# A change to a kernel

A Trainium2 kernel in raw Bass. Each change is traced through the code before it is run; then its result is given, and at the end why.

## The inputs

From the reference program:

~~~python
D_MODEL = 1024
BATCH = 1
SEQ = 256
DEPTH = 1
N_MIXERS = 4
HEAD_DIM = 64
N_Q_HEADS = D_MODEL // HEAD_DIM
N_KV_HEADS = 4
GQA_GROUP = N_Q_HEADS // N_KV_HEADS
ATTN_Q_DIM = N_Q_HEADS * HEAD_DIM
ATTN_KV_DIM = N_KV_HEADS * HEAD_DIM
ATTN_IN_DIM = ATTN_Q_DIM + 2 * ATTN_KV_DIM
SWA_WINDOW = 128
SWA_BLOCK = 128
MOBA_BLOCK = 256
MOBA_TOP_K = 3
MOBA_Q_CHUNK = 64
GLA_HEADS = 4
GLA_KEY_DIM = D_MODEL // (2 * GLA_HEADS)
GLA_VAL_DIM = D_MODEL // GLA_HEADS
GLA_GATE_RANK = 16
GLA_GATE_TEMP = 16.0
GLA_IN_DIM = 2 * GLA_HEADS * GLA_KEY_DIM + 2 * GLA_HEADS * GLA_VAL_DIM + GLA_GATE_RANK
HGRN_EXPAND = 128
HGRN_HEADS = D_MODEL // HGRN_EXPAND
HGRN_KEY_DIM = HGRN_EXPAND
HGRN_VAL_DIM = D_MODEL // HGRN_HEADS
HGRN_IN_DIM = 4 * D_MODEL
LIN_CHUNK = 64
D_FF = ((8 * D_MODEL + 3 * 256 - 1) // (3 * 256)) * 256
RMS_EPS = 1e-6
DEPTH_2 = 2
N_EVEN = (DEPTH_2 + 1) // 2
N_ODD = DEPTH_2 // 2
A_WIDTH = D_MODEL // 2
A_HEADS = 4
A_HEAD_DIM = A_WIDTH // A_HEADS
C_NOPE = 64
def setup_inputs(seed=0):
    out = dict(first_inputs(seed))
    for name, value in second_inputs(seed + 1).items():
        if name != "x":
            out[name + "_2"] = value
    return out
def setup_inputs(seed=0):
    import zlib
    import numpy as np
    out = dict(_drawn_inputs(seed))
    spreads = {}
    factors = {'norm_mix': 3.932,
     'norm_ffn': 3.049,
     'ab_norm_2': 3.131,
     'ab_head_g_2': 8.0,
     'ab_v_g_2': 6.694,
     'ab_bs_2': 6.406,
     'c_norm_2': 8.0,
     'c_q_g_2': 8.0,
     'c_kv_g_2': 8.0,
     'ffn_norm_2': 2.67,
     'final_norm_2': 2.84}
    for name, (base, spread) in spreads.items():
        noise = np.random.default_rng([zlib.crc32(name.encode()), seed]).standard_normal(out[name].shape)
        drawn = base * np.exp(spread * noise) if base else spread * noise
        out[name] = __import__('jax').numpy.asarray(drawn.astype(out[name].dtype))
    for name, factor in factors.items():
        out[name] = (out[name] * factor).astype(out[name].dtype)
    return out
~~~

## The kernel

This version passes the check below. Parts that the changes do not touch are left out, as marked.

~~~python
import math
from contextlib import ExitStack
import concourse.bass as bass
from concourse import mybir
F32 = mybir.dt.float32
F32R = mybir.dt.float32r
I32 = mybir.dt.int32
ALU = mybir.AluOpType
ACT = mybir.ActivationFunctionType
AX = mybir.AxisListType.X
P = 128
SEQ = 256
NT = SEQ // P
DM = 1024
KT = DM // P
# ... lines 16 to 21 left out
CW = 256
N1 = FF1 // CW
N2 = FF2 // CW
AH, AD = 4, 128
AW = AH * AD
# ... lines 27 to 37 left out
class Chunk:
    def __init__(self, index, slot, use, prev, shape):
        self.index, self.slot, self.use, self.prev, self.shape = index, slot, use, prev, shape
def weight_schedule():
# ... lines 42 to 45 left out
    sched = {}
    def add(phase, shape, slot=None):
        if slot is None:
# ... lines 49 to 55 left out
    for _ in range(6):
        add("swa_in", (KT, CW))
# ... lines 58 to 60 left out
    add("ffn1", (KT, CW), up)
    add("ffn1", (KT, CW), spare)
    for _ in range(N1 - 2):
        add("ffn1", (KT, CW), gate)
        add("ffn1", (2, DM), down)
        add("ffn1", (KT, CW), up)
    add("ffn1", (KT, CW), gate)
    add("ffn1", (KT, CW), up)
# ... lines 69 to 72 left out
    for i in range(13):
        add("ab_in", (KT, 16 if i == 2 else CW))
    for _ in range(4):
        add("ab_out", (2, DM))
    def squared_relu(phase):
        add(phase, (KT, CW))
        add(phase, (KT, CW))
        for _ in range(N2 - 2):
            add(phase, (2, DM))
            add(phase, (KT, CW))
# ... lines 83 to 85 left out
    for n in (CW, CW, CW):
        add("c_in", (KT, n))
# ... lines 88 to 91 left out
    for _ in range(4):
        add("c_out", (2, DM))
    squared_relu("ffn2b")
    return sched, count[0]
def build(nc, t_in, out):
    sched, n_chunks = weight_schedule()
    order = [c for phase in sched.values() for c in phase]
    ctx = ExitStack()
    with ctx:
# ... lines 101 to 110 left out
        xT_hi = sb("xT_hi", [P, NT, KT, P], F32R)
        xT_lo = sb("xT_lo", [P, NT, KT, P], F32R)
# ... lines 113 to 118 left out
        sel = sb("sel", [AH, AH, P])
        one = sb("one", [AH, 1])
# ... lines 121 to 168 left out
        ab_v1 = take(P, NT, AH, AD + 1)
        ab_u = take(P, BG, SEQ)
        ab_vb = take(P, NT, BG * P)
        ab_sig = take(P, AH, SEQ)
        ab_e = take(P, 2, 2, SWA_COLS)
        num_at = used[0]
        ab_num = take(P, 2, AH, NT, AD + 1)
# ... lines 176 to 179 left out
        ab_t = take(P, NT, 4, AH)
        ab_em = take(P, 2, NT, AH)
        ab_rd = take(P, 2, AH, NT)
        ab_dd = take(P, 2, AH, NT)
        used[0] = num_at
        g_raw = take(16, SEQ)
        g_w = take(AH, 2, SEQ)
        g_B = take(AH, 2, SEQ)
        g_M = take(AH, 2, SEQ)
        g4 = x_norm[0:AH, 0, :].rearrange("p (k t) -> p k t", k=4)
        g_am = x_norm[0:AH, 1, :].rearrange("p (k t) -> p k t", k=4)
        g_nM = x_norm[0:AH, 0, 0:2 * SEQ].rearrange("p (d t) -> p d t", d=2)
# ... lines 192 to 211 left out
        S = {n: ctx.enter_context(nc.semaphore(n)) for n in (
            "hi_done lo_done mm_done acc_done x0_loaded x1_loaded sinks_loaded small_loaded ws_loaded pos_loaded "
            "gain_loaded cgain_loaded consts_ready dist_step "
            "resid_ready ssq_ready rstd_step rstd_ready xn_ready t_psum xTh_ready xTl_ready "
# ... lines 216 to 227 left out
        ).split()}
# ... lines 229 to 234 left out
        phase_of_norm = {1: "swa_out", 2: "ffn1", 4: "ab_out", 5: "ffn2a", 6: "c_out", 7: "ffn2b"}
# ... lines 236 to 252 left out
        def _(sp):
            sp.dma_start(x_res[:, 0], t_in["x"][0, 0:P]).then_inc(S["x0_loaded"], 16)
            def load(ch, src, it=0, stride=0):
                if ch.prev is not None:
# ... lines 257 to 288 left out
            for a, ch in zip(at, sched["ab_in"]):
# ... lines 290 to 314 left out
            for i, ch in enumerate(sched["c_out"]):
# ... lines 316 to 326 left out
        def _(pool):
# ... lines 328 to 343 left out
            pool.affine_select(out=sel[:], in_=sel[:], compare_op=ALU.not_equal, fill=1.0, base=0,
                               pattern=[[-1, AH], [0, P]], channel_multiplier=1).then_inc(S["consts_ready"], 1)
# ... lines 346 to 366 left out
                                         pattern=[[sign, P]], channel_multiplier=-sign)
                ins.then_inc(S["dist_step"], 1)
            norm((0, 0), (0, 1))
            next_gain(0)
            norm((1, 0), (1, 1))
            next_gain(1)
            norm((2, 0), (3, 0), (2, 1), (3, 1))
            next_gain(2)
            next_gain(3)
            pool.memset(ab_pad[:, :, 0:2], 0.0)
            pool.memset(ab_pad[:, :, 2 + SEQ:PADW], 0.0)
            pool.memset(ab_v1[:, :, :, AD:AD + 1], 1.0).then_inc(S["pads_ready"], 1)
            def masks(h):
                pool.wait_ge(S["e_exp"], 4 * (h + 1))
                for d, at, sign in ((0, 0, 1), (0, 2 * P, 1), (1, 0, -1), (1, 2 * P, -1)):
                    e = ab_e[:, h % 2, d, at:at + P]
                    last = pool.affine_select(out=e, in_=e, compare_op=ALU.is_ge, fill=0.0, base=0,
                                              pattern=[[sign, P]], channel_multiplier=-sign)
                    last.then_inc(S["e_ready"], 1)
            def group_rstd(sumsq, ready, count=1, at=slice(0, 8)):
                pool.wait_ge(S[sumsq], count)
                step(pool.tensor_scalar(ab_ms[:, at], ab_ss[:, at], 1.0 / P, EPS, ALU.mult, ALU.add))
                pool.tensor_tensor(ab_rs[:, at], ab_ms[:, at], minus_half[:, at], ALU.pow).then_inc(S[ready], 1)
            group_rstd("vb_sumsq", "vb_rstd")
            for h in range(AH):
                masks(h)
            pool.wait_ge(S["vn_ready"], 1)
            for p in range(2):
                group_rstd("h_sumsq", "h_rstd", p + 1, slice(4 * p, 4 * p + 4))
            norm((4, 0), (4, 1))
            next_gain(4)
            pool.dma_start(c_gain[:, 0:QL], t_in["c_q_g_2"].broadcast_to([P, QL])).then_inc(S["cgain_loaded"], 16)
            pool.dma_start(c_gain[:, QL:QL + KVL], t_in["c_kv_g_2"].broadcast_to([P, KVL])).then_inc(S["cgain_loaded"], 16)
            norm((5, 0), (5, 1))
            next_gain(5)
            for t in range(NT):
                pool.wait_ge(S["c_ssq"], 2 * t + 2)
                for j, n in ((0, QL), (1, KVL)):
                    step(pool.tensor_scalar(c_ms[:, t, j:j + 1], c_ss[:, t, j:j + 1], 1.0 / n, EPS, ALU.mult, ALU.add))
                pool.tensor_tensor(c_rs[:, t], c_ms[:, t], minus_half[:, 0:2], ALU.pow).then_inc(S["c_rstd"], 1)
            norm((6, 0), (6, 1))
            norm((7, 0), (7, 1))
        @block.scalar
        def _(act):
            chain = [0]
            def step(ins):
                chain[0] += 1
                ins.then_inc(S["act_chain"], 1)
                act.wait_ge(S["act_chain"], chain[0])
            split = [0]
            def high(ch, it=0, stride=0):
                act.wait_ge(loaded[ch.slot], 16 * (ch.use + 1) + it * (16 if stride else 0))
                if ch.prev is not None:
                    act.wait_ge(S["mm_done"], ch.prev + 1 + it * stride)
                act.activation(view(w_hi, ch), view(w_raw, ch), ACT.Copy).then_inc(S["hi_done"], 1)
            def high_half(ch, half):
                if half == 0:
                    act.wait_ge(loaded[ch.slot], 16 * (ch.use + 1))
                    act.wait_ge(S["mm_done"], ch.prev + 1)
                ins = act.activation(view(w_hi, ch)[:, half], view(w_raw, ch)[:, half], ACT.Copy)
                if half:
                    ins.then_inc(S["hi_done"], 1)
            def high_upto(index):
                while split[0] < min(index, n_chunks):
                    high(order[split[0]])
                    split[0] += 1
# ... lines 433 to 461 left out
            def enter(use, n, early, then):
                sum_squares(n, 0)
                sum_squares(n, 1, (0,))
                transposed_high(use, 0)
                sum_squares(n, 1, (1,))
                high_upto(early)
                transposed_high(use, 1)
                high_upto(then)
# ... lines 470 to 472 left out
            high_upto(1)
            transposed_high(0, 0)
            high_upto(2)
            transposed_high(0, 1)
            high_upto(SLOTS)
            act.wait_ge(S["mm_done"], c[0].index + 1)
            act.activation(swa_v.rearrange("p a b -> p (a b)"), bank[5][:], ACT.Copy).then_inc(S["swa_v_ready"], 1)
            high_upto(c[1].index + 1 + SLOTS)
# ... lines 481 to 507 left out
            high_upto(c[2].index + 1 + SLOTS)
# ... lines 509 to 511 left out
            high_upto(c[3].index + 1 + SLOTS)
            swa_probabilities(1)
            high_upto(c[4].index + 1 + SLOTS)
            queries(3)
            swa_transposed(1)
            high_upto(c[5].index + 1 + SLOTS)
            swa_probabilities(2)
            swa_transposed(2)
            high_upto(o[0].index + 1 + SLOTS)
            swa_probabilities(3)
            high_upto(o[1].index + 1 + SLOTS)
# ... lines 523 to 535 left out
                act.activation(ff_hi[0][:], bank[2][:].rearrange("p (a b) -> p a b", a=2), ACT.Copy).then_inc(S[ready], 1)
            silu_gate(c[0], 0)
            high_upto(c[3].index + 1)
            first_hidden_high("ff1_t", 1, "ff1_hi")
            high_upto(c[4].index + 1)
            silu_gate(c[2], 1)
            high(c[5])
            high(c[6])
            hidden_high(1)
            high(c[7])
            with act.Fori(0, N1 - 4) as it:
                silu_gate(c[5], 2, it)
                high(c[8], it, 3)
                high(c[9], it, 3)
                hidden_high(2, it)
                high(c[10], it, 3)
            silu_gate(c[-7], N1 - 2)
            high(c[-4])
            hidden_high(N1 - 2)
            for ch in c[-3:]:
                high(ch)
# ... lines 557 to 566 stand in the diff
            c = sched["ab_in"]
            high_upto(c[2].index + 1)
            transposed_high(2, 1)
            high_upto(c[0].index + SLOTS)
            for i in range(2):
                ch = c[i]
                act.wait_ge(S["mm_done"], ch.index + 1)
                for t in range(NT):
                    last = act.activation(ab_v1[:, t, 2 * i:2 * i + 2, 0:AD],
                                          bank[AB_BANK[i]][:, t * 256:t * 256 + 256].rearrange("p (a b) -> p a b", a=2), ACT.Copy)
                last.then_inc(S["v1_ready"], 1)
                high_upto(ch.index + 1 + SLOTS)
            act.wait_ge(S["small_loaded"], 64)
            act.wait_ge(S["mm_done"], c[2].index + 1)
            act.activation(g_raw, bank[0][0:16, 0:SEQ], ACT.Identity, bias=gate_b[:]).then_inc(S["g_raw_ready"], 1)
            act.wait_ge(S["g_raw_ready"], 1)
            for k in range(4):
                act.dma_start(g4[:, k, :], g_raw[4 * k:4 * k + 4, :]).then_inc(S["g4_loaded"], 16)
            act.wait_ge(S["pads_ready"], 1)
            act.wait_ge(S["params_ready"], 1)
            high_upto(c[2].index + 1 + SLOTS)
            def pairs(i):
                return bank[AB_BANK[i]][:].rearrange("p (a b) -> p a b", a=2)
            for i in range(4):
# ... lines 591 to 597 left out
                high_upto(ch.index + 1 + SLOTS)
# ... lines 599 to 602 left out
            for i in range(2):
# ... lines 604 to 606 left out
                high_upto(ch.index + 1 + SLOTS)
# ... lines 608 to 642 left out
            high_upto(c[9].index + 1 + SLOTS)
            numerators(1)
            decay_weights(3)
            high_upto(c[10].index + 1 + SLOTS)
# ... lines 647 to 652 left out
            high_upto(c[11].index + 1 + SLOTS)
            full_high(4)
            full_high(5)
            high_upto(c[12].index + 1 + SLOTS)
# ... lines 657 to 659 left out
            high_upto(o[0].index + 1 + SLOTS)
            high_upto(o[1].index + 1 + SLOTS)
# ... lines 662 to 668 left out
            def squared_relu(f, after):
# ... lines 670 to 673 left out
                high_upto(c[4].index + 1)
                relu_square(f, c[1], 1, 1)
                high_upto(c[5].index + 1)
# ... lines 677 to 687 left out
                split[0] = c[-3].index + 1
                high_upto(c[-2].index + 1)
                relu_square(f, c[-5], N2 - 2, 0)
                high_upto(c[-1].index + 2)
                relu_square(f, c[-3], N2 - 1, 1)
                high_upto(c[-1].index + 1 + after)
# ... lines 694 to 719 left out
            def keys_values(i):
                act.wait_ge(S["mm_done"], sched["c_ukv"][i].index + 1)
                for n in range(2):
                    for src, dst in kv_parts(i, n, 0):
                        last = act.activation(dst, src, ACT.Copy)
# ... lines 725 to 727 left out
            high_upto(c[0].index + 1 + SLOTS)
            high_upto(c[1].index + 1 + SLOTS)
# ... lines 730 to 733 left out
            high_upto(c[2].index + 1 + SLOTS)
            queries(2)
            latents_high(1)
            high_upto(q[0].index + 1 + SLOTS)
            keys_values(0)
            keys_values(1)
            def mla_probabilities(h):
                act.wait_ge(S["c_nmax"], h + 1)
                for t in range(NT):
                    act.activation(c_p[:, h % 2, t], bank[2 + h % 2][:, t * SEQ:(t + 1) * SEQ], ACT.Exp, scale=CD ** -0.5,
                                   bias=c_nm[:, h, t:t + 1], accum_out=c_sum[:, t, h:h + 1]).then_inc(S["c_probs"], 1)
            def output_high(half):
                for t in range(NT):
                    act.wait_ge(S["t_psum"], 4 * 5 + 2 * half + t + 1)
                    act.activation(xT_hi[:, t, 4 * half:4 * half + 4, :].rearrange("p k c -> p (k c)"),
                                   bank[2 * half + t][:], ACT.Copy).then_inc(S["xTh_ready"], 1)
            def mla_transposed_p(h):
                act.wait_ge(S["c_pt_psum"], h + 1)
                act.activation(c_pT[:, h % 2].rearrange("p a b -> p (a b)"), bank[4 + h % 2][:], ACT.Copy).then_inc(S["c_pt_ready"], 1)
            for h in range(CH + 1):
                if h < CH:
                    mla_probabilities(h)
                if h == CH:
# ... lines 757 to 767 stand in the diff
            enter(6, 6, 0, c[3].index + 1)
            squared_relu(1, 0)
            sum_squares(7, 0)
            sum_squares(7, 1)
        @block.vector
        def _(dve):
            chain = [0]
            def step(ins):
                chain[0] += 1
                ins.then_inc(S["dve_chain"], 1)
                dve.wait_ge(S["dve_chain"], chain[0])
            split = [0]
            def low(ch, it=0, stride=0):
                dve.wait_ge(S["hi_done"], ch.index + 1 + it * stride)
                dve.tensor_tensor(view(w_lo, ch), view(w_raw, ch), view(w_hi, ch).bitcast(F32),
                                  ALU.subtract).then_inc(S["lo_done"], 1)
            def low_half(ch, half):
                if half == 0:
                    dve.wait_ge(S["hi_done"], ch.index + 1)
                ins = dve.tensor_tensor(view(w_lo, ch)[:, half], view(w_raw, ch)[:, half],
                                        view(w_hi, ch)[:, half].bitcast(F32), ALU.subtract)
                if half:
                    ins.then_inc(S["lo_done"], 1)
            def low_upto(index):
                while split[0] < min(index, n_chunks):
                    low(order[split[0]])
                    split[0] += 1
            def normalise(n, t, dst):
                dve.wait_ge(S["gain_loaded"], 16 * (n + 1))
                dve.wait_ge(S["rstd_ready"], turn[n, t])
# ... lines 798 to 805 stand in the diff
                                      xT_hi[:, t, k, :].rearrange("p k c -> p (k c)").bitcast(F32),
                                      ALU.subtract).then_inc(S["xTl_ready"], 1)
            def add_residual(n, t, js=(0, 1)):
                for j in js:
                    d = HALF_D[j]
                    if (t, j) == (1, 1):
                        dve.wait_ge(S["mm_done"], sched[phase_of_norm[n]][-1].index + 1)
                    else:
                        dve.wait_ge(S["acc_done"], 3 * additions[n] + 2 * t + j + 1)
                    dve.tensor_tensor(x_res[:, t, d], x_res[:, t, d], bank[4 + 2 * t + j][:],
                                      ALU.add).then_inc(S["resid_ready"], 1)
            def enter(use, n, early, then):
# ... lines 818 to 825 stand in the diff
                low_upto(then)
            def rope_angles():
                dve.wait_ge(S["pos_loaded"], 16)
                dve.wait_ge(S["consts_ready"], 3)
                step(dve.tensor_copy(pos_f[:], pos_i[:]))
                for t in range(NT):
                    step(dve.tensor_scalar(ang[:, t], freq[:], pos_f[:, t:t + 1], None, ALU.mult))
                magic = 1.5 * 2 ** 23
                step(dve.tensor_scalar(turns[:], ang[:], 1.0 / (2 * math.pi), magic, ALU.mult, ALU.add))
                step(dve.tensor_scalar(turns[:], turns[:], -magic, None, ALU.add))
                two_pi = (6.28125, 1.93500518798828125e-3, 3.01992e-7)
                two_pi = (two_pi[0], two_pi[1], 2 * math.pi - two_pi[0] - two_pi[1])
                for part in two_pi:
                    step(dve.scalar_tensor_tensor(out=ang[:], in0=turns[:], scalar=-part, in1=ang[:],
                                                  op0=ALU.mult, op1=ALU.add))
                limit = 3.141592
                step(dve.tensor_scalar(ang[:], ang[:], limit, -limit, ALU.min, ALU.max))
                step(dve.scalar_tensor_tensor(out=cosr[:], in0=ang[:], scalar=-1.0, in1=ang[:], op0=ALU.mult, op1=ALU.min))
                dve.tensor_scalar(cosr[:], cosr[:], math.pi / 2, None, ALU.add).then_inc(S["rope_angle"], 1)
            c = sched["swa_in"]
            normalise(0, 0, x_norm)
            low_upto(1)
# ... lines 848 to 850 left out
            low_upto(2)
            low_upto(SLOTS)
# ... lines 853 to 855 left out
            for half in range(2):
                for dst in range(2):
                    last = dve.tensor_copy(k_dst[64 * dst:64 * dst + 64, :, half, :], k_ps[64 * half:64 * half + 64, :, :])
            last.then_inc(S["swa_k_ready"], 1)
            low_upto(c[1].index + 1 + SLOTS)
# ... lines 861 to 903 left out
            low_upto(c[2].index + 1 + SLOTS)
            swa_bias(1)
            low_upto(c[3].index + 1 + SLOTS)
            swa_output(0)
            swa_bias(2)
            low_upto(c[4].index + 1 + SLOTS)
            swa_output(1)
            swa_bias(3)
            low_upto(c[5].index + 1 + SLOTS)
            swa_output(2)
            low_upto(o[0].index + 1 + SLOTS)
            swa_operand(2)
            low_upto(o[1].index + 1 + SLOTS)
# ... lines 917 to 932 left out
            dve.wait_ge(S["mm_done"], c[1].index + 1)
            dve.tensor_tensor(ff_h[:], ff_act[:], bank[1][:].rearrange("p (a b) -> p a b", a=2),
                              ALU.mult).then_inc(S["ff1_h"], 1)
            first_hidden_low("ff1_hi", 1, "ff1_lo")
            low_upto(c[4].index + 1)
            low(c[5])
            low(c[6])
            hidden(c[4], 1)
            low(c[7])
            with dve.Fori(0, N1 - 4) as it:
                low(c[8], it, 3)
                low(c[9], it, 3)
                hidden(c[7], 2, it)
                low(c[10], it, 3)
            low(c[-4])
            hidden(c[-5], N1 - 2)
            for ch in c[-3:]:
                low(ch)
            hidden(c[-3], N1 - 1, buf=1)
            split[0] = c[-1].index + 1
# ... lines 953 to 961 stand in the diff
            low_upto(c[2].index + 1)
            normalise(3, 1, x_norm)
            transposed_low(2, 1)
            low_upto(c[0].index + SLOTS)
            dve.wait_ge(S["params_ready"], 1)
            for ch in c[0:3]:
                low_upto(ch.index + 1 + SLOTS)
            def conv(i):
                dve.wait_ge(S["qk_padded"], i + 1)
                dve.wait_ge(S["conv_begun"], i + 1)
                taps = [j for j in range(CONV) if j != CONV // 2]
                for j in taps:
                    for f in (2 * i, 2 * i + 1):
                        ins = dve.scalar_tensor_tensor(out=ab_cv[:, f], in0=ab_pad[:, f, j:j + SEQ],
                                                       scalar=pcols[:, 8 * j + f:8 * j + f + 1], in1=ab_cv[:, f],
                                                       op0=ALU.mult, op1=ALU.add)
                    if j != taps[-1]:
                        step(ins)
                    else:
                        ins.then_inc(S["conv_ready"], 1)
            conv(0)
            low_upto(c[3].index + 1 + SLOTS)
# ... lines 984 to 987 left out
            def gate_rows():
# ... lines 989 to 992 left out
                for d, w in enumerate(ways):
                    last = dve.tensor_tensor_scan(g_B[:, d, w], one[:].broadcast_to([AH, SEQ]), g_w[:, d, w], 0.0, ALU.mult, ALU.add)
# ... lines 995 to 1001 left out
            for i in range(1, 4):
                conv(i)
                low_upto(c[3 + i].index + 1 + SLOTS)
# ... lines 1005 to 1008 left out
            low_upto(c[7].index + 1 + SLOTS)
            low_upto(c[8].index + 1 + SLOTS)
# ... lines 1011 to 1047 left out
            low_upto(c[9].index + 1 + SLOTS)
# ... lines 1049 to 1065 left out
                step(last)
                hsum = ab_num[:, 0, hs, :, 0:AD]
                step(dve.tensor_tensor(hsum, hsum, ab_num[:, 1, hs, :, 0:AD], ALU.add))
                step(dve.tensor_tensor(sq[:, hs], hsum, hsum, ALU.mult))
                dve.tensor_reduce(ab_ss[:, 4 * p:4 * p + 4], ab_sq[:, 4 * p:4 * p + 4], axis=AX,
                                  op=ALU.add).then_inc(S["h_sumsq"], 1)
            def normalised_outputs(p):
                hs = slice(2 * p, 2 * p + 2)
                dve.wait_ge(S["h_rstd"], p + 1)
                rs = ab_rs[:, 4 * p:4 * p + 4].rearrange("p (h t) -> p h t", t=NT).unsqueeze(3).broadcast_to([P, 2, NT, AD])
                dve.tensor_tensor(sq[:, hs], ab_num[:, 0, hs, :, 0:AD], rs, ALU.mult).then_inc(S["hn_ready"], 1)
            def gated_outputs(p):
                dve.wait_ge(S["sig_ready"], p + 1)
                dve.wait_ge(S["hT_psum"], p + 1)
                for h in (2 * p, 2 * p + 1):
                    dve.scalar_tensor_tensor(out=ab_cv[:, 4 + h], in0=bank[2 + p][:, (h % 2) * SEQ:(h % 2) * SEQ + SEQ],
                                             scalar=pcols[:, 40 + h:41 + h], in1=ab_sig[:, h],
                                             op0=ALU.mult, op1=ALU.mult).then_inc(S["ab_full"], 1)
            sq = ab_sq.rearrange("p (h t) c -> p h t c", t=NT)
            sumsq_of_outputs(0)
            weighted_scores(3)
            low_upto(c[10].index + 1 + SLOTS)
            normalised_outputs(0)
            gated_outputs(0)
            for j in range(4):
                full_low(j)
            sumsq_of_outputs(1)
            low_upto(c[11].index + 1 + SLOTS)
            normalised_outputs(1)
            full_low(4)
            full_low(5)
            gated_outputs(1)
            low_upto(c[12].index + 1 + SLOTS)
            full_low(6)
            full_low(7)
            o = sched["ab_out"]
            low_upto(o[0].index + 1 + SLOTS)
            low_upto(o[1].index + 1 + SLOTS)
            enter(3, 4, 0, sched["ffn2a"][3].index + 1)
            def hidden2(f, i, buf, it=0):
                dve.wait_ge(S["ff2_relu"], N2 * f + i + 1 + 2 * it)
                dve.tensor_tensor(ff_h[:], ff_act[:], ff_act[:], ALU.mult).then_inc(S["ff2_h"], 1)
                dve.wait_ge(S["ff2_h"], N2 * f + i + 1 + 2 * it)
                dve.wait_ge(S["ff2_hi"], N2 * f + i + 1 + 2 * it)
                dve.tensor_tensor(ff_lo[buf][:], ff_h[:], ff_hi[buf][:].bitcast(F32), ALU.subtract).then_inc(S["ff2_lo"], 1)
            def squared_relu(f, after):
                c = sched[ffn_phases[f]]
                dve.wait_ge(S["ff2_relu"], N2 * f + 1)
                dve.tensor_tensor(ff_h[:], ff_act[:], ff_act[:], ALU.mult).then_inc(S["ff2_h"], 1)
                first_hidden_low("ff2_hi", N2 * f + 1, "ff2_lo")
                low_upto(c[4].index + 1)
                hidden2(f, 1, 1)
                low_upto(c[5].index + 1)
# ... lines 1119 to 1127 left out
                split[0] = c[-3].index + 1
                low_upto(c[-2].index + 1)
                hidden2(f, N2 - 2, 0)
                low_upto(c[-1].index + 2)
                hidden2(f, N2 - 1, 1)
                low_upto(c[-1].index + 1 + after)
# ... lines 1134 to 1179 left out
            def keys_values(i):
                dve.wait_ge(S["mm_done"], sched["c_ukv"][i].index + 1)
                for n in range(2):
                    for src, dst in kv_parts(i, n, 1):
                        last = dve.tensor_copy(dst, src)
# ... lines 1185 to 1187 left out
            low_upto(c[0].index + 1 + SLOTS)
            latents_low(0)
            low_upto(c[1].index + 1 + SLOTS)
            latents(1)
            rope_key(0)
            low_upto(c[2].index + 1 + SLOTS)
# ... lines 1194 to 1198 left out
            low_upto(q[0].index + 1 + SLOTS)
# ... lines 1200 to 1209 left out
                dve.wait_ge(S["c_scores"], h + 1)
                step(dve.tensor_reduce(c_mx[:, h], bank[2 + h % 2][:].rearrange("p (t k) -> p t k", t=NT), axis=AX, op=ALU.max))
                dve.tensor_scalar(c_nm[:, h], c_mx[:, h], -(CD ** -0.5), None, ALU.mult).then_inc(S["c_nmax"], 1)
            def output_low(half):
                for t in range(NT):
                    dve.wait_ge(S["xTh_ready"], 4 * 5 + 2 * half + t + 1)
                    k = slice(4 * half, 4 * half + 4)
                    dve.tensor_tensor(xT_lo[:, t, k, :].rearrange("p k c -> p (k c)"), bank[2 * half + t][:],
                                      xT_hi[:, t, k, :].rearrange("p k c -> p (k c)").bitcast(F32),
                                      ALU.subtract).then_inc(S["xTl_ready"], 1)
            def mla_output(half):
                dve.wait_ge(S["c_o_psum"], 8 * half + 8)
                hs = slice(8 * half, 8 * half + 8)
                step(dve.reciprocal(c_rden[:, :, hs], c_sum[:, :, hs]))
                for t in range(NT):
                    r = c_rden[:, t, hs].unsqueeze(2).broadcast_to([P, 8, CV])
                    dve.tensor_tensor(x_norm[:, t, 512 * half:512 * half + 512].rearrange("p (h d) -> p h d", d=CV),
                                      bank[6 + t][:].rearrange("p (h d) -> p h d", d=CV), r, ALU.mult).then_inc(S["c_o_ready"], 1)
            for h in range(CH + 1):
                if h < CH:
# ... lines 1230 to 1244 stand in the diff
            squared_relu(1, 0)
            for t in range(NT):
                add_residual(7, t)
                normalise(7, t, x_norm)
        @block.tensor
        def _(pe):
            def product(out, sh, sl, mh, ml, first, last):
                pe.matmul(out, sh, mh, start=first, stop=False)
                pe.matmul(out, sh, ml, start=False, stop=False)
                return pe.matmul(out, sl, mh, start=False, stop=last)
            def arrived(ch, it=0, stride=0):
                pe.wait_ge(S["lo_done"], ch.index + 1 + it * stride)
            def feature_major(ch, dst, between=None):
                hi, lo = view(w_hi, ch), view(w_lo, ch)
                n = ch.shape[1]
                for f in range(max(1, n // P)):
                    w = min(n, P)
                    o = dst[0:w, f * SEQ:(f + 1) * SEQ].rearrange("p (t c) -> p t c", t=NT)
                    if f == 1 and between:
                        between()
                    for k in range(KT):
# ... lines 1266 to 1275 stand in the diff
                        last.then_inc(S[tile0], 1)
                    if t == NT - 1:
                        last.then_inc(S["mm_done"], 1)
            def accumulate(ch, stat_hi, stat_lo, first=False, end=False, ts=(0, 1), phase_end=False, norm=None):
                hi, lo = view(w_hi, ch), view(w_lo, ch)
                for t in ts:
                    for j in range(2):
                        if norm and (t, j) == (1, 1):
                            transpose_tile(0, norm)
                        for k in range(2):
                            last = product(bank[4 + 2 * t + j][:], stat_hi(t, k), stat_lo(t, k),
                                           hi[:, k, 512 * j:512 * j + 512], lo[:, k, 512 * j:512 * j + 512],
                                           first and k == 0, end and k == 1)
                        if phase_end and (t, j) != (1, 1):
                            last.then_inc(S["acc_done"], 1)
                    if t == NT - 1:
                        last.then_inc(S["mm_done"], 1)
            def operand_out(ch, i, **more):
                arrived(ch)
                accumulate(ch, lambda t, k: xT_hi[:, t, 2 * i + k, :], lambda t, k: xT_lo[:, t, 2 * i + k, :], **more)
            def transpose_tile(t, n=None):
                for half in range(2):
                    if n is not None:
                        pe.wait_ge(S["xn_ready"], half_turn(n, t, half))
                    for k in range(4):
                        kk = 4 * half + k
                        last = pe.transpose(bank[2 * t + half][:, k * P:(k + 1) * P],
                                            x_norm[:, t, kk * P:(kk + 1) * P], ident[:])
                    last.then_inc(S["t_psum"], 1)
# ... lines 1305 to 1320 stand in the diff
            def hidden_transposes(ready, count, done):
                def blocks():
                    pe.wait_ge(S[ready], count)
                    for k in range(2):
                        for t in range(NT):
                            at = (NT * k + t) * P
                            last = pe.transpose(bank[2][:, at:at + P], ff_h[:, t, k * P:(k + 1) * P], ident[:])
                    last.then_inc(S[done], 1)
                return blocks
# ... lines 1330 to 1339 stand in the diff
            enter(0, 0, [by_tile(c[0], halves(5))])
            whole(c[1], bank[4])
            def swa_queries(i):
                arrived(c[2 + i])
                if i == 2:
                    pe.wait_ge(S["swa_k_ready"], 1)
                if i == 3:
                    pe.wait_ge(S["swa_v_ready"], 1)
                feature_major(c[2 + i], bank[(6, 7, 4, 5)[i]])
            swa_queries(0)
            pe.wait_ge(S["consts_ready"], 2)
            pe.wait_ge(S["small_loaded"], 64)
            pe.transpose(bank[0][:, 0:48], prows, ident[0:48, 0:48]).then_inc(S["params_psum"], 1)
            pe.wait_ge(S["ws_loaded"], 32)
            for g in range(BG):
                last = pe.transpose(bank[1][:, g * P:(g + 1) * P], ws[:, g, :], ident[:])
            last.then_inc(S["wsT_psum"], 1)
            swa_queries(1)
            pe.wait_ge(S["params_ready"], 1)
            pe.wait_ge(S["wsT_ready"], 1)
            def swa_scores(h):
# ... lines 1361 to 1425 left out
            operand_out(o[2], 2, ts=(0,))
            swa_operand(3)
            pe.wait_ge(S["swa_ol_ready"], 4)
            operand_out(o[3], 3, ts=(0,), end=True, phase_end=True)
            operand_out(o[2], 2, ts=(1,))
            operand_out(o[3], 3, ts=(1,), end=True, phase_end=True, norm=1)
            c = sched["ffn1"]
            def down(ch, i, it=0, buf=0, **more):
                arrived(ch, it, 3)
                pe.wait_ge(S["ff1_lo"], i + 1 + it)
                accumulate(ch, lambda t, k: ff_hi[buf][:, k, t * P:(t + 1) * P],
                           lambda t, k: ff_lo[buf][:, k, t * P:(t + 1) * P], **more)
            def gate(ch, i, it=0, **more):
                arrived(ch, it, 3)
                pe.wait_ge(S["ff1_sg"], i + it)
                feature_major(ch, bank[0], **more)
            enter(1, 1, [by_tile(c[0], halves(0)), by_tile(c[1], halves(1))])
# ... lines 1443 to 1455 left out
            down(c[-2], N1 - 2, ts=(0,))
            down(c[-1], N1 - 1, buf=1, ts=(0,), end=True, phase_end=True)
            down(c[-2], N1 - 2, ts=(1,))
            down(c[-1], N1 - 1, buf=1, ts=(1,), end=True, phase_end=True)
            c = sched["ab_in"]
            def projection(i):
                arrived(c[i])
                if i in (7, 8):
                    token_major(c[i], halves(AB_BANK[i]))
                else:
                    feature_major(c[i], bank[AB_BANK[i]])
            enter(2, 3, [by_tile(c[i], halves(AB_BANK[i])) for i in range(2)])
            for i in range(2, 9):
                if i == 8:
                    pe.wait_ge(S["g_raw_ready"], 1)
                projection(i)
                if i == 8:
                    pe.wait_ge(S["g_rows_ready"], 1)
                    pe.wait_ge(S["qk_padded"], 1)
                    for t in range(NT):
                        for k in range(4):
                            at = 16 * t + 4 * k
                            last = pe.transpose(bank[1][:, at:at + 4], g_am[:, k, t * P:(t + 1) * P], ident[0:AH, 0:AH])
# ... lines 1479 to 1488 left out
            def scores_T(h):
# ... lines 1490 to 1495 left out
                q, k = ab_pad[:, h, 0:SEQ], ab_pad[:, AH + h, 0:SEQ]
# ... lines 1497 to 1522 left out
            pe.wait_ge(S["qk_padded"], 4)
            projection(9)
            decay_rows(0)
            decay_rows(1)
            projection(10)
            scores_T(0)
            scores_T(1)
            summed(0)
            decay_rows(2)
            spatial_mixing()
            scores_T(2)
            summed(1)
            decay_rows(3)
            pe.wait_ge(S["sp_read"], BG)
            projection(11)
            scores_T(3)
            summed(2)
            def outputs_T(p):
                pe.wait_ge(S["hn_ready"], p + 1)
                for h in (2 * p, 2 * p + 1):
                    for t in range(NT):
                        at = (h % 2) * SEQ + t * P
                        last = pe.transpose(bank[2 + p][:, at:at + P], ab_sq[:, 2 * h + t, :], ident[:])
                last.then_inc(S["hT_psum"], 1)
            outputs_T(0)
            projection(12)
            summed(3)
            o = sched["ab_out"]
            pe.wait_ge(S["ab_lo"], 4)
            pe.wait_ge(S["num_ready"], 8)
            pe.wait_ge(S["sig_ready"], 2)
            operand_out(o[0], AB_OUT_ORDER[0], first=True)
            operand_out(o[1], AB_OUT_ORDER[1], ts=(0,))
            outputs_T(1)
            operand_out(o[1], AB_OUT_ORDER[1], ts=(1,))
            pe.wait_ge(S["ab_lo"], 8)
            for t in range(NT):
                operand_out(o[2], AB_OUT_ORDER[2], ts=(t,))
                operand_out(o[3], AB_OUT_ORDER[3], ts=(t,), end=True, phase_end=True, norm=4)
            def up2(ch, buf, it=0):
                arrived(ch, it, 4)
                feature_major(ch, bank[buf])
            def down2(f, ch, i, buf, it=0, **more):
                arrived(ch, it, 4)
                pe.wait_ge(S["ff2_lo"], N2 * f + i + 1 + 2 * it)
                accumulate(ch, lambda t, k: ff_hi[buf][:, k, t * P:(t + 1) * P],
                           lambda t, k: ff_lo[buf][:, k, t * P:(t + 1) * P], **more)
            def squared_relu(f, use, n):
                c = sched[ffn_phases[f]]
                enter(use, n, [by_tile(c[0], halves(0))])
# ... lines 1573 to 1582 left out
                for t in range(NT):
                    down2(f, c[-2], N2 - 2, 0, ts=(t,))
                    down2(f, c[-1], N2 - 1, 1, ts=(t,), end=True, phase_end=True, norm=(5, None)[f])
            squared_relu(0, 3, 4)
            c = sched["c_in"]
            visits = []
            for i, ch in enumerate(c):
                n = ch.shape[1]
                dst = [bank[4 + 2 * t + i // 2][:, (i % 2) * CW:(i % 2) * CW + n] for t in range(NT)]
                visits.append(by_tile(ch, dst, tile0="c_in0_done" if i == 2 else None))
# ... lines 1593 to 1599 left out
            enter(4, 5, visits, before_last=lambda: latents(0))
            def queries(i, t):
                ch = sched["c_uq"][i]
                arrived(ch)
                token_major(ch, [bank[b][:] for b in C_UQ_BANK[i]], QL // P, ts=(t,), tile0="c_uq0_done")
# ... lines 1605 to 1695 left out
            o = sched["c_out"]
            pe.wait_ge(S["xTl_ready"], 4 * 5 + 2)
            operand_out(o[0], 0, first=True, ts=(0,))
            output_T(1)
            operand_out(o[1], 1, ts=(0,))
            operand_out(o[0], 0, first=True, ts=(1,))
            operand_out(o[1], 1, ts=(1,))
            pe.wait_ge(S["xTl_ready"], 4 * 5 + 4)
            for t in range(NT):
                operand_out(o[2], 2, ts=(t,))
                operand_out(o[3], 3, ts=(t,), end=True, phase_end=True, norm=6)
# ... lines 1707 to 1725 left out
~~~

## The check

Each version is built for the chip and then run in the instruction-level simulator with its race detector on. The run must end, and the outputs must be finite and agree with the reference within bounds. A version can fail by a data race, a semaphore race, a deadlock, NaN or inf, wrong values, a read of memory that it has not written, or a refusal by the build. The simulator fills memory that was never written with NaN and refuses most reads of bytes that still belong to an earlier tile.

## Change 1, to the kernel above

~~~diff
--- before.py
+++ after.py
@@ -557,10 +557,9 @@
             silu_gate(c[-4], N1 - 1)
             hidden_high(N1 - 1, buf=1)
             split[0] = c[-1].index + 1
-            high_upto(c[-1].index + 1 + 1)
+            high_upto(c[-1].index + 1 + 2)
             sum_squares(2, 0)
             sum_squares(3, 0)
-            high_upto(sched["ab_in"][1].index + 1)
             sum_squares(2, 1)
             transposed_high(2, 0)
             sum_squares(3, 1)
@@ -757,11 +756,12 @@
                     output_high(0)
                 if h >= 1:
                     mla_transposed_p(h - 1)
-                if 2 <= h < 10:
-                    high_half(sched["c_out"][h // 2 - 1], h % 2)
-            split[0] = sched["c_out"][-1].index + 1
+                if h in (2, 4, 6, 8):
+                    high_half(sched["c_out"][(h - 2) // 4], int(h // 2 % 2 == 0))
+            split[0] = sched["c_out"][1].index + 1
             output_high(1)
             c = sched["c_out"]
+            high_upto(c[3].index + 1)
             for ch in c[:2]:
                 high_upto(ch.index + 1 + SLOTS)
             c = sched["ffn2b"]
@@ -798,8 +798,8 @@
                 for d in HALF_D:
                     dve.scalar_tensor_tensor(out=dst[:, t, d], in0=x_res[:, t, d], scalar=rstd[:, t:t + 1],
                                              in1=gain[:, n % 2, d], op0=ALU.mult, op1=ALU.mult).then_inc(S["xn_ready"], 1)
-            def transposed_low(n, t):
-                for half in range(2):
+            def transposed_low(n, t, halves=(0, 1)):
+                for half in halves:
                     dve.wait_ge(S["xTh_ready"], 4 * n + 2 * t + half + 1)
                     k = slice(4 * half, 4 * half + 4)
                     dve.tensor_tensor(xT_lo[:, t, k, :].rearrange("p k c -> p (k c)"), bank[2 * t + half][:],
@@ -818,8 +818,9 @@
                 add_residual(n, 0)
                 normalise(n, 0, x_norm)
                 add_residual(n, 1, (0,))
-                transposed_low(use, 0)
+                transposed_low(use, 0, (0,))
                 add_residual(n, 1, (1,))
+                transposed_low(use, 0, (1,))
                 normalise(n, 1, x_norm)
                 low_upto(early)
                 transposed_low(use, 1)
@@ -953,9 +954,9 @@
             low_upto(c[-1].index + 1 + 1)
             c = sched["ab_in"]
             add_residual(2, 0)
+            low_upto(c[1].index + 1)
             normalise(2, 0, x_res)
             normalise(3, 0, x_norm)
-            low_upto(c[1].index + 1)
             add_residual(2, 1)
             transposed_low(2, 0)
             normalise(2, 1, x_res)
@@ -1230,15 +1231,16 @@
                     mla_qk(h)
                 if h >= 1:
                     mla_max(h - 1)
-                if 4 <= h < 12:
-                    low_half(sched["c_out"][h // 2 - 2], h % 2)
+                if h in (4, 6, 8, 10):
+                    low_half(sched["c_out"][(h - 4) // 4], h // 2 % 2)
                 if h == 10:
                     mla_output(0)
-            split[0] = sched["c_out"][-1].index + 1
+            split[0] = sched["c_out"][1].index + 1
             output_low(0)
             mla_output(1)
             output_low(1)
             c = sched["c_out"]
+            low_upto(c[3].index + 1)
             low_upto(c[0].index + 1 + SLOTS)
             low_upto(c[1].index + 1 + SLOTS)
             enter(6, 6, 0, sched["ffn2b"][3].index + 1)
@@ -1266,10 +1268,12 @@
                         last = product(o, hi[:, k, f * w:(f + 1) * w], lo[:, k, f * w:(f + 1) * w],
                                        xT_hi[:, :, k, :], xT_lo[:, :, k, :], k == 0, k == KT - 1)
                 last.then_inc(S["mm_done"], 1)
-            def token_major(ch, dst, kts=KT, k0=0, ts=(0, 1), tile0=None):
+            def token_major(ch, dst, kts=KT, k0=0, ts=(0, 1), tile0=None, low_count=None):
                 hi, lo = view(w_hi, ch), view(w_lo, ch)
                 for t in ts:
                     for k in range(kts):
+                        if low_count and k % 4 == 0:
+                            pe.wait_ge(S["xTl_ready"], low_count + k // 4)
                         last = product(dst[t], xT_hi[:, t, k0 + k, :], xT_lo[:, t, k0 + k, :], hi[:, k, :], lo[:, k, :],
                                        k == 0, k == kts - 1)
                     if t == 0 and tile0:
@@ -1305,16 +1309,17 @@
             def enter(use, n, visits, before_last=None):
                 if n in (0, 3):
                     transpose_tile(0, n)
-                pe.wait_ge(S["xTl_ready"], 4 * use + 2)
-                visits[0](0)
+                visits[0](0, low_count=4 * use + 1)
                 transpose_tile(1, n)
                 for visit in visits[1:]:
                     visit(0)
-                pe.wait_ge(S["xTl_ready"], 4 * use + 4)
                 for visit in visits:
                     if before_last and visit is visits[-1]:
                         before_last()
-                    visit(1)
+                    if visit is visits[0]:
+                        visit(1, low_count=4 * use + 3)
+                    else:
+                        visit(1)
             def whole(ch, dst, **more):
                 arrived(ch)
                 feature_major(ch, dst, **more)
@@ -1330,10 +1335,10 @@
             def halves(b):
                 return [bank[b][:, t * CW:(t + 1) * CW] for t in range(NT)]
             def by_tile(ch, dst, **more):
-                def visit(t):
+                def visit(t, low_count=None):
                     if t == 0:
                         arrived(ch)
-                    token_major(ch, dst, ts=(t,), **more)
+                    token_major(ch, dst, ts=(t,), low_count=low_count, **more)
                 return visit
             pe.wait_ge(S["consts_ready"], 1)
             c = sched["swa_in"]
~~~

### Trace

1. The diff, hunk by hunk.
 - Scalar, end of `ffn1`: `high_upto(c[-1].index + 1 + 2)` comes before the sums of squares, and the later `high_upto(sched["ab_in"][1].index + 1)` goes. It touches `w_hi` and `hi_done`.
 - Scalar, MLA loop: `high_half` of `c_out` runs at h in (2, 4, 6, 8), chunks 0 and 1 only. Chunks 2 and 3 move to `high_upto(c[3].index + 1)` after `output_high(1)`.
 - Vector `transposed_low` gains `halves`.
 - Vector `enter`: half 1 of tile 0 comes after `add_residual(n, 1, (1,))`. It touches `xT_lo`, `xTl_ready`, bank 1.
 - Vector, start of `ab_in`: `low_upto(c[1].index + 1)` moves before `normalise(2, 0, x_res)`.
 - Vector, MLA loop: `low_half` runs at h in (4, 6, 8, 10), chunks 0 and 1. Chunks 2 and 3 follow `output_low(1)`.
 - Tensor `token_major`, `enter`, `by_tile`: the wait on `xTl_ready` is split per half through `low_count`.

2. Scalar and Vector at the start of `ab_in`. Does the earlier `high` of `ab_in[1]` wait for something that needs the sums of squares? `high` waits for `loaded` and for `mm_done` at `ch.prev + 1`. At that point Tensor is running the `down(...)` calls, which wait for `lo_done` and `ff1_lo`, already supplied earlier in Scalar's and Vector's programs. Vector runs `add_residual(2, 0)` first, then waits for `hi_done` of `ab_in[1]`, which Scalar now raises before `sum_squares(2, 0)`. The two moves match each other, so there is no cycle in the printed lines. The gate of the SP load at lines 257 to 288 is left out.

3. Tensor's split wait. For `use` = 1, `low_count` is 5 for tile 0: k = 0 waits for 5 and k = 4 waits for 6. Tile 1 waits for 7 and 8. For `use` = 0 the count is 1, which is truthy. Vector increments in the order half 0, half 1 per tile, before and after the reorder, so 4*use+1 does mean half 0. `xT_hi` of that half is covered, since `transposed_low` waits for `xTh_ready` first. Later visits come after k = 4 of visit 0 in Tensor's queue, so they hold the full count.

4. Does the earlier start write a PSUM bank still being read? In `enter(1, 1, ...)` visit 0 writes `halves(0)`, bank 0. Count 5 means that Vector has finished reading bank 0, and Scalar before it. Bank 1, still read for half 1, is written by visit 1 only, after count 6. `c_in` visit 0 writes bank 4 for tile 0, which `add_residual(5, 0)` read earlier in Vector's program. The `squared_relu` phases use `halves(0)`. `enter(2, 3, ...)` uses `AB_BANK[0]`, whose value is left out, so that bank stays open.

5. Vector's reorder in `enter`. Half 1 now waits behind `add_residual(n, 1, (1,))`, that is, behind `mm_done` of the previous phase's last chunk. Tensor issues that product before `enter`, so its wait for 4*use+2 at k = 4 does not sit in front of it. That order is satisfiable.

6. The new MLA indices, by hand. Scalar: h = 2 gives chunk 0 half `int(1 % 2 == 0)` = 0; h = 4 gives chunk 0 half 1; h = 6 gives chunk 1 half 0; h = 8 gives chunk 1 half 1. Vector: h = 4 gives chunk 0 half 0, h = 6 chunk 0 half 1, h = 8 chunk 1 half 0, h = 10 chunk 1 half 1. Each half is converted once and in order. The question left is the interleaving, because `hi_done` is raised only under `if half:`.

7. Scalar, trip h = 4. Its order is `mla_probabilities(4)`, then `mla_transposed_p(3)`, then `high_half(c_out[0], 1)`. The first line of `mla_probabilities` is `act.wait_ge(S["c_nmax"], h + 1)`, so it needs `c_nmax` >= 5.

8. Vector, trip h = 4. Its order is `mla_qk(4)`, `mla_max(3)`, `low_half(c_out[0], 0)`. The maximum's body (its `def` line is left out, but its lines use h, wait for `c_scores` at h + 1 and increment `c_nmax`) adds one per head, so after `mla_max(3)` the value is 4. `low_half` with half 0 then executes `dve.wait_ge(S["hi_done"], ch.index + 1)`. The fifth increment of `c_nmax` belongs to `mla_max(4)`, in Vector's trip h = 5, behind that wait.

9. Can anything else satisfy either wait? `hi_done` reaches `c_out[0].index + 1` only when Scalar converts that chunk's second half, since chunks are converted in index order; that is now in Scalar's trip 4, behind the wait for `c_nmax` >= 5. So Scalar waits for Vector's trip 5, and Vector in trip 4 waits for the end of Scalar's trip 4. Each engine takes its own stream in order, and the Trainium skill describes Scalar and Vector queues as strict FIFO, so neither wait can be passed over.

10. Was the old spacing free of this? Chunk 0's half 1 ran in Scalar's trip 3, which needs `c_nmax` >= 4, supplied by `mla_max(3)` just before `low_half` in Vector's trip 4. Chunk 1 ran in Scalar's trip 5 against Vector's trip 6, `c_nmax` 6 against 6. The old schedule met exactly; the new one is one head short. Chunk 1 repeats the fault: Scalar raises `hi_done` in trip 8 after needing 9, while Vector in trip 8 has supplied 8.

11. The tail. Chunks 2 and 3 on Scalar follow `output_high(1)`, which needs `output_T(1)`; Tensor issues that after `operand_out(o[0], ..., ts=(0,))`, needing chunk 0 alone. Tensor asks for chunks 2 and 3 after `xTl_ready` 24. The tail alone would be satisfiable, but it lies beyond the blocked trip.

12. Weighing. The circular wait at h = 4 between `c_nmax` and `hi_done` holds on every schedule and involves only printed waits and increments. The unseen `AB_BANK[0]` could at worst add an earlier bank conflict, but nothing printed shows one. The forecast is a deadlock in the MLA head loop.

Verdict before the run: it deadlocks (chance of passing: 3 in 100).

### Result

The version deadlocked.

~~~text
DeadlockException: Deadlock detected!
simulate(): machine quiescent with 37 timeline(s) still parked — deadlock:
  core 0 I-1132: parked on SemWait { wait: SyncWait { sync_type: semaphore, id: 208, ant_name: Some("c_nmax"), wait_mode: sem_ge_imm, wait_value: Some(5), wait_reg: None }, receive_overhead_ns: 8 }
  core 0 I-2079: parked on SemWait { wait: SyncWait { sync_type: semaphore, id: 100, ant_name: Some("hi_done"), wait_mode: sem_ge_imm, wait_value: Some(101), wait_reg: None }, receive_overhead_ns: 7 }
[cut]
~~~

## Trying a fix

Step 9 found this cycle: the message's `c_nmax` 5 is Scalar's wait in trip 4, its `hi_done` 101 Vector's for `c_out[0]`; the rest is cut. Vector's conversion must follow `mla_max(4)`. Moving its trips one later also mends chunk 1 and keeps Scalar's spread.

~~~diff
--- before.py
+++ after.py
@@ -1232,5 +1232,5 @@
                 if h >= 1:
                     mla_max(h - 1)
-                if h in (4, 6, 8, 10):
+                if h in (5, 7, 9, 11):
                     low_half(sched["c_out"][(h - 4) // 4], h // 2 % 2)
                 if h == 10:
~~~

At h = 5 and 9 `mla_max` supplies `c_nmax` 5 and 9 before Vector waits, so Scalar's trips 4 and 8 can finish. The index and half expressions still give chunk 0 halves 0, 1, then chunk 1 halves 0, 1. Vector again trails Scalar by one trip, as in the passing kernel. The risk is Tensor's left-out head loop, on which `mla_transposed_p(3)` and `mla_transposed_p(7)` depend, and the unrun tail; the kept spacing makes a pass likely. Chance of passing: 90 in 100.

The patched version passed the check.

The run confirms that the cycle is gone at both chunks and that the rest of the change, tail included, passes the simulator; the patched version was not run on a chip. The patch cures the fault and adds no wait. It runs each of Vector's four halves one trip later than change 1 did, so chunk 1's second half now follows `mla_output(0)`. The same line mends both chunks, and no other printed place shows the slip.

## Why change 1 failed

The rule is that a wait must not stand ahead, in its engine's program, of an increment on which the producer of the awaited count depends. It follows from the code's waits, with the Trainium skill's strict FIFO queues for Scalar and Vector. Before the change, Scalar finished each chunk one trip before Vector began it, which protected these lines. A chip would hang too (not run).

The trace in hindsight. Steps 7 to 9 decided the case, and they hold.

Step 10 foresaw a second meeting, at chunk 1, that the failing run never reached. Its count of the old spacing, one trip from Scalar to Vector, is the spacing that the patched version restores.

Step 2 rested partly on the left-out SP load, and step 4 left `AB_BANK[0]` open. The patched version leaves the early conversion of `ab_in[1]` and the `token_major` split as they were, so its pass covers both points in the simulator only. The same holds for step 11's tail, which the failing run did not reach.

To carry over. When a wait, or the increment that it awaits, moves in an engine's program, compare each count that the producer needs first with the count that the waiting engine has given, directly or through other engines, before its own wait.
